# A change to a kernel

A Trainium2 kernel in raw Bass. Each change is traced through the code before it is run; then its result is given, and at the end why.

## The inputs

From the reference program:

~~~python
D_MODEL = 1024
BATCH = 1
SEQ = 512
DEPTH = 1
N_META = 16
BLOCK = 128
META_PAD = BLOCK - N_META
HEAD_DIM = 64
SB_HEADS = (D_MODEL // 2) // HEAD_DIM
RWKV_HEADS = (D_MODEL // 2) // HEAD_DIM
SB_WIDTH = SB_HEADS * HEAD_DIM
RWKV_WIDTH = RWKV_HEADS * HEAD_DIM
MIX_WIDTH = SB_WIDTH + RWKV_WIDTH
D_FF = 2816
W_LORA = 32
A_LORA = 32
G_LORA = 96
N_RWKV_COLS = 3 * RWKV_WIDTH + W_LORA + A_LORA + G_LORA
IN_COLS = 3 * SB_WIDTH + N_RWKV_COLS
RMS_EPS = 1e-6
LNX_EPS = 64e-5
GRID_W = 64
A_HEADS = 4
B_HEADS = 8
NA_ROWS_MAX = 8
NA_COLS = 16
C_HEADS = 8
C_KV_HEADS = 2
WINDOW = 128
T5_BUCKETS = 32
T5_MAX_DIST = 128
N_BRANCH = 3
BRANCH_W = 512
A_COLS = 3 * A_HEADS * 2 * HEAD_DIM
B_COLS = 3 * B_HEADS * HEAD_DIM
C_COLS = (C_HEADS + 2 * C_KV_HEADS) * HEAD_DIM
IN_COLS_2 = A_COLS + B_COLS + C_COLS
EPS = 1e-6
NEG = -1e30
_drawn_inputs = setup_inputs
def setup_inputs(seed=0):
    out = dict(first_inputs(seed))
    for name, value in second_inputs(seed + 1).items():
        if name != "x":
            out[name + "_2"] = value
    return out
def setup_inputs(seed=0):
    import zlib
    import numpy as np
    out = dict(_drawn_inputs(seed))
    spreads = {}
    factors = {'ffn1_norm': 4.651,
     'mix_norm': 2.909,
     'rwkv_w_up': 3.522,
     'rwkv_k_k': 20.167,
     'rwkv_k_a': 2.77,
     'rwkv_lnx_w': 21.291,
     'rwkv_lnx_b': 21.362,
     'ffn2_norm': 6.824,
     'lambda_q2_2': 4.614,
     'lambda_k2_2': 175.288,
     'subln_gain_2': 2.885,
     'sink_logits_2': 66.333,
     'norm_ffn2_2': 3.049}
    for name, (base, spread) in spreads.items():
        noise = np.random.default_rng([zlib.crc32(name.encode()), seed]).standard_normal(out[name].shape)
        drawn = base * np.exp(spread * noise) if base else spread * noise
        out[name] = __import__('jax').numpy.asarray(drawn.astype(out[name].dtype))
    for name, factor in factors.items():
        out[name] = (out[name] * factor).astype(out[name].dtype)
    return out
~~~

## The kernel

This version passes the check below. Parts that the changes do not touch are left out, as marked.

~~~python
import math
from contextlib import ExitStack
import numpy as np
import concourse.bass as bass
from concourse import mybir
F32 = mybir.dt.float32
F32R = mybir.dt.float32r
ALU = mybir.AluOpType
ACT = mybir.ActivationFunctionType
AX = mybir.AxisListType
D = 1024
DT = D // 128
NM, SEQ = 16, 512
L = NM + SEQ
HALF = L // 2
DFF = 2816
FT = DFF // 128
HD = 64
# ... lines 19 to 22 left out
CH = 64
# ... lines 24 to 29 left out
FRONT = CH - NM
LP = FRONT + L
VECS = {}
def _vec_columns():
    at = 0
    for name, n in [("ffn1_norm", 8), ("mix_norm", 8), ("ffn2_norm", 8), ("final_norm", 8),
                    ("mu", 12), ("mu_wa", 1), ("mu_g", 1), ("w0", 4), ("a0", 4), ("k_k", 4),
                    ("k_a", 4), ("r_k", 4), ("lnx_w", 4), ("lnx_b", 4), ("norm_ffn1_2", 8),
                    ("norm_mix_2", 8), ("norm_ffn2_2", 8), ("final_norm_2", 8), ("subln", 1),
                    ("lq1", 1), ("lk1", 1), ("lq2", 1), ("lk2", 1)]:
        VECS[name] = at
        at += n
    return at
# ... lines 43 to 49 stand in the diff
    + [f"level_{b}" for b in LEVELS])}
C_RESET = C_CHUNK + 64 * len(CHUNK)
C_COLMASK = C_RESET + L
NCONST = C_COLMASK + SEQ
def shape_constants():
    c = np.zeros((128, NCONST), np.float32)
    p, f = np.arange(128)[:, None], np.arange(128)[None, :]
    def put(name, m):
        c[:, CONSTS[name]:CONSTS[name] + 128] = m
# ... lines 59 to 64 stand in the diff
    s, t = p % CH, np.arange(CH)[None, :]
    put_chunk("neg_strict", np.where(s < t, -1.0, 0.0))
    put_chunk("strict", s < t)
    for name in ("incl", "incl_again"):
        put_chunk(name, s <= t)
    put_chunk("first_t", np.where((s // 2 == t // 2) & (s % 2 == 1) & (t % 2 == 0), -1.0, 0.0))
    put_chunk("first_u", np.where((s // 2 == t // 2) & (s % 2 == 0) & (t % 2 == 1), -1.0, 0.0))
    for name in ("ident", "ident_again"):
# ... lines 73 to 75 left out
    reset = np.ones(L, np.float32)
# ... lines 77 to 119 left out
def unit_places(dram):
    return {name: i for i, (name, _) in enumerate(weight_plan(dram))}
SEMAPHORES = (
    ["load", "cst", "eps", "small", "gate_up", "rows", "stored"]
    + [f"x{k}" for k in range(DT)] + [f"w_in{i}" for i in range(NR)]
    + ["w_hi", "w_lo", "w_used",
       "n_hi", "n_lo", "sq", "acc", "rsum", "root", "inv", "spread", "rt",
       "scaled", "silu", "h1", "h2", "h_hi", "h_lo", "added", "w_added", "normed",
       "qk", "v_out", "raw0", "sh_raw", "sh_diff", "sh_mix", "tanh",
       "sb_ends", "sb_z", "sb_keep", "sb_scan", "sb_diff", "sb_turn", "sb_pt", "sb_val", "sb_copy", "a_neg",
       "kn", "lora", "sig", "asig", "ksq", "lw", "ran", "dec", "dinv", "knorm", "am", "kp", "rk", "rkb", "kroot",
       "ends", "chi", "rho", "bonus", "guard", "rec", "kk", "kappa", "kap", "beta",
       "cleared", "scored", "nb", "xc", "fscored", "turned", "bcv", "t1", "tu", "xv", "vh",
# ... lines 133 to 147 stand in the diff
    def __init__(self, engine, sems):
        self.engine, self.sems, self.passed = engine, sems, {}
    def wait_ge(self, name, value):
        if value > self.passed.get(name, 0):
            self.passed[name] = value
            self.engine.wait_ge(self.sems[name], value + GOES_ON.get(name, ("", 0))[1])
def taken_in_turn(takes, slots):
    at = {}
    for i, (name, _) in enumerate(takes):
        at[name] = (i % slots, takes[i - slots][1] if i >= slots else ("load", 0))
# ... lines 158 to 209 left out
        for _ in range(pieces):
# ... lines 211 to 259 left out
def mixer_slots(order, count):
    wide, outs, probs, turns, stats = [], [], [], [], []
# ... lines 262 to 280 left out
def build(nc, dram, out):
    ctx = ExitStack()
    with ctx:
        S = {name: ctx.enter_context(nc.semaphore("s_" + name)) for name in SEMAPHORES}
# ... lines 285 to 288 left out
        def place(name, at, *shape, dtype=F32):
            n = -(-int(np.prod(shape)) // 8) * 8
            assert at % 8 == 0 and at + n <= total_cols, (name, at, n, total_cols)
            while name in names:
                name += "_"
            names.add(name)
            t = nc.alloc_sbuf_tensor_at(name, [128, *shape], dtype, offset=base + 4 * at)
            return t[tuple(slice(None) for _ in range(len(shape) + 1))], at + n
        X, at = place("X", 0, DT, L)
        WR, at = place("WR", at, NR, SLOT)
        WH, at = place("WH", at, NSPLIT, SLOT, dtype=F32R)
        WL, at = place("WL", at, NSPLIT, SLOT, dtype=F32R)
        CST, at = place("CST", at, NCONST)
        VEC, at = place("VEC", at, NVEC)
        RT, at = place("RT", at, L)
        TMP, at = place("TMP", at, 4, L)
        SM, at = place("SM", at, 64)
        ENDS, at = place("ENDS", at, 4, 1 + SEQ // CH)
        EPSV = SM[:, 62:64]
        RCOL = SM[:, 56:61]
        AT_N = at
        NHI, at = place("NHI", at, DT, L, dtype=F32R)
        NLO, at = place("NLO", at, DT, L, dtype=F32R)
        FREE = at
        ACC, _ = place("ACC", (total_cols - L) // 8 * 8, L)
        HH, at = place("HH", FREE, FT, L, dtype=F32R)
        HL, at = place("HL", at, FT, L, dtype=F32R)
        PS = ctx.enter_context(nc.psum_tensor("PS", [128, 8, 512], F32))
        bias_rows = nc.dram_tensor("bias_rows", [2, 12, NREL], F32).ap()
        Y, KEEP = place("Y", FREE, DT, L)
        QK, at = place("QK", KEEP, 8, L)
        V, at = place("V", at, 5, 512)
        AT_RKV = at
        GAP = AT_RKV - KEEP
        CHANNELS, at = place("CHANNELS", KEEP, GAP + 12 * LP)
        RKV = CHANNELS[:, GAP:].rearrange("p (a n) -> p a n", a=12)
        WA, at = place("WA", at, L)
        XG, AFTER_XG = place("XG", at, L)
        RAW, _ = place("RAW", AFTER_XG, 2, L + 1)
        LORA, _ = place("LORA", AFTER_XG + 4 * L, 2, 512)
        KEEPS, at = place("KEEPS", AT_N, 4, 1344)
        PROD, at = place("PROD", at, 1344)
        RENEW, at = place("RENEW", at, 1344)
        assert at <= FREE
        AFTER, _ = place("AFTER", AFTER_XG, 1792)
        TURNED = [TMP.rearrange("p a n -> p (a n)")[:, 0:1792], AFTER]
        KAPPA, BETA = (CHANNELS[:, 4 * LP * i:4 * LP * (i + 1)].rearrange("p (a n) -> p a n", a=4) for i in range(2))
        LORA_G, at = place("LORA_G", KEEP + 8 * LP, 512)
# ... lines 337 to 345 stand in the diff
        KAPPA_T, BETA_T = KAPPA[:, :, FRONT:LP], BETA[:, :, FRONT:LP]
        chunk_homes = []
        flat_tmp = TMP.rearrange("p a n -> p (a n)")
        def chunk_home(s, at, small):
            NB, at = place(f"NB{s}", at, 4, 2, CH)
            XC, at = place(f"XC{s}", at, 4, 2, CH)
            TU, at = place(f"TU{s}", at, 2, 4, CH)
            BCV, at = place(f"BCV{s}", at, 3, 4, HD)
            if small is None:
                rest = []
                for name in ("LT", "PM", "VH"):
                    t, at = place(f"{name}{s}", at, 4, CH)
# ... lines 358 to 363 left out
        at = chunk_home(0, AT_N, None)
        at = chunk_home(1, at, None)
        at = chunk_home(2, at, 0)
        assert at <= FREE
        at = chunk_home(3, AFTER_BONUS, 768)
        assert at <= (total_cols - L) // 8 * 8
        RS, SA = (flat_tmp[:, 1536 + 256 * i:1792 + 256 * i].rearrange("p (a n) -> p a n", a=4) for i in range(2))
        STT, _ = place("STT", KEEP + 8 * LP + 1024, 4, HD)
        CEN, at = place("CEN", AFTER_BONUS, 2, L)
        SQ2, at = place("SQ2", at, 2, L)
        MEAN, at = place("MEAN", at, 2, L)
        YHI, _ = place("YHI", KEEP, DT, L, dtype=F32R)
        YLO, _ = place("YLO", AT_RKV, DT, L, dtype=F32R)
        QK2, at = place("QK2", FREE, 22, L)
        VA, at = place("VA", at, 5, 512)
        VB, at = place("VB", at, 5, 512)
        VC, AFTER_V = place("VC", at, 5, 128)
        ROWS, at = place("ROWS", AFTER_V, 2, NREL)
        HOT, at = place("HOT", at, NREL)
        TAB, at = place("TAB", at, 12)
        WIN, at = place("WIN", at, NREL)
        Y2, _ = place("Y2", AFTER_V, 12, SEQ)
        YL, _ = place("YL", AFTER_V, 12, SEQ, dtype=F32R)
        YH, at = place("YH", FREE, 12, SEQ, dtype=F32R)
        MH, at = place("MH", at, DT, SEQ, dtype=F32R)
        ML, at = place("ML", at, DT, SEQ, dtype=F32R)
        assert at <= AFTER_V
        P, at = place("P", AT_N, 6, L)
        PT, at = place("PT", at, 2, 640)
        HANK, at = place("HANK", at, 2, 912)
        BIAS, at = place("BIAS", at, 4, L)
        RA, at = place("RA", at, 16)
        assert at <= FREE
        SINK = SM[:, 8:16]
        def cst(name, rows=128, cols=128):
            return CST[0:rows, CONSTS[name]:CONSTS[name] + cols]
        def vec(name, i=0, lo=0, hi=128):
            return VEC[lo:hi, VECS[name] + i:VECS[name] + i + 1]
        def pcols(pair, R, lo=0, hi=128):
# ... lines 403 to 405 left out
        def v2(t):
            return t.rearrange("p (a b) -> p a b", a=2)
        def two(pair):
            return PS[:, 2 * pair:2 * pair + 2, 0:HALF]
# ... lines 410 to 415 left out
        scale = HD ** -0.5
        def ffn_takes(f):
            s = FFN[f][5]
            takes = []
            for m in range(FT):
                takes.append((("gate", f, m), ("scaled", FT * f + m + 1)))
                if m == 0:
                    takes.append((("root", s), ("rt", ROOTS[s])))
                takes.append((("up", f, m), ("h1", FT * f + m + 1)))
            return takes + [(("down", f, m), ("added", DT * f + m + 1)) for m in range(DT)]
        def heads_takes(root, sem):
            first = [(("head", sem, 0), (sem, 1)), (("root", root), ("rt", ROOTS[root]))]
            return first + [(("head", sem, i), (sem, i + 1)) for i in range(1, 8)]
        def value_takes(name, copies, sem):
            return [((name, x), (sem, copies)) for x in range(3)]
        pair_of = taken_in_turn(
# ... lines 432 to 442 stand in the diff
            for name, sem in (("m1", "mean"), ("m2", "sdev"), ("ggate", "fin")):
                takes += [((name, c), (sem, c + 1)) for c in (2 * g, 2 * g + 1)]
        takes += [(("w_out", m), ("w_added", m + 1)) for m in range(DT)]
        takes += ffn_takes(1) + [(("root", 3), ("rt", ROOTS[3]))] + ffn_takes(2)
        takes += heads_takes(5, "qk2") + value_takes("a_v", 5, "v_out2")
        takes += [(("brow", x), ("rowc", 3)) for x in range(2)]
        takes += [(("head", "qk2", i), ("qk2", i + 1)) for i in range(8, 16)] + value_takes("b_v", 10, "v_out2")
        takes += [(("head", "qk2", i), ("qk2", i + 1)) for i in range(16, 22)] + value_takes("c_v", 15, "v_out2")
        takes += [(("lam",), ("lam", 3))]
        pair_of.update(taken_in_turn(takes, 4))
        takes = []
# ... lines 454 to 462 left out
        takes = square_tmp(0) + ffn_tmp(0) + square_tmp(1) + [(("shift", i), ("sh_mix", i + 1)) for i in range(14)]
# ... lines 464 to 495 left out
        def pe_product(e, q, pair_name, parts, halves, R, done, ready=None):
# ... lines 497 to 499 left out
            for name, n in parts:
# ... lines 501 to 503 left out
                for k in range(n):
# ... lines 505 to 507 left out
                    cols = slice(k * 128, k * 128 + 128)
# ... lines 509 to 527 left out
        def pe_spread(e, q, s, R):
            pair, _ = pair_of["root", s]
# ... lines 530 to 535 left out
        def act_root(e, q, s, R):
            pair, _ = pair_of["root", s]
# ... lines 538 to 540 left out
            e.activation(RCOL[:, first:5], PS[:, 2 * pair + 1, HALF + first:HALF + 5], ACT.Sqrt, bias=EPSV[:, 0:1],
                         scale=1.0 / D).then_inc(S["root"], 1)
        def act_spread(e, q, s, R):
            pair, _ = pair_of["root", s]
# ... lines 545 to 548 left out
        def dve_root(e, q, s, R):
            first = tiles_in(R)[0][0]
            q.wait_ge("root", s + 1)
            e.reciprocal(RCOL[:, first:5], RCOL[:, first:5]).then_inc(S["inv"], 1)
# ... lines 553 to 558 left out
        def dve_split(e, q, i):
            if i < len(plan):
                w = plan[i][1].shape[1]
                q.wait_ge("w_hi", i + 1)
                e.tensor_tensor(WL[:, i % NSPLIT, 0:w], WR[:, i % NR, 0:w],
                                WH[:, i % NSPLIT, 0:w].bitcast(F32), ALU.subtract).then_inc(S["w_lo"], 1)
        def act_square(e, q, s, k, R):
            if k == 0:
                q.wait_ge("rsum", s)
                e.activation(tcols(ACC, R), tcols(X[:, 0, :], R), ACT.Square).then_inc(S["sq"], 1)
            else:
                slot, free = tmp_of["sq", s, k]
                q.wait_ge(*free)
                e.activation(tcols(TMP[:, slot, :], R), tcols(X[:, k, :], R), ACT.Square).then_inc(S["sq"], 1)
        def pool_squares(e, q, s, R):
            for k in range(1, DT):
                slot, _ = tmp_of["sq", s, k]
                q.wait_ge("sq", DT * s + k + 1)
                q.wait_ge("acc", 7 * s + k - 1)
                e.tensor_tensor(tcols(ACC, R), tcols(ACC, R), tcols(TMP[:, slot, :], R),
                                ALU.add).then_inc(S["acc"], 1)
        def act_gained(e, q, gain, k, R):
            hi, x = tcols(NHI[:, k, :], R), tcols(X[:, k, :], R)
            e.activation(hi, x, ACT.Copy, scale=vec(gain, k)).then_inc(S["n_hi"], 1)
        def dve_gained(e, q, ng, gain, k, R):
            hi, lo, x = (tcols(t[:, k, :], R) for t in (NHI, NLO, X))
            q.wait_ge("n_hi", DT * ng + k + 1)
            e.scalar_tensor_tensor(out=lo, in0=x, scalar=vec(gain, k), in1=hi.bitcast(F32), op0=ALU.mult,
                                   op1=ALU.subtract).then_inc(S["n_lo"], 1)
# ... lines 588 to 601 left out
        def act_ffn(e, q, f, after):
            R, gate, up, down, ng, s = FFN[f]
            for m in range(FT):
                slot, _ = tmp_of["h", f, m]
# ... lines 606 to 621 left out
        def dve_ffn(e, q, f, after):
            R, gate, up, down, ng, s = FFN[f]
            for m in range(FT):
# ... lines 625 to 638 left out
                e.tensor_tensor(tt, tt, pcols(pair_of["up", f, m][0], R), ALU.mult).then_inc(S["h1"], 1)
# ... lines 640 to 642 left out
                e.tensor_tensor(tcols(HL[:, m, :], R), tt, tcols(HH[:, m, :], R).bitcast(F32),
                                ALU.subtract).then_inc(S["h_lo"], 1)
            for m in range(DT):
# ... lines 646 to 648 left out
                e.scalar_tensor_tensor(out=tcols(X[:, m, :], R), in0=pcols(pair_of["down", f, m][0], R), scalar=0.5,
                                       in1=tcols(X[:, m, :], R), op0=ALU.mult, op1=ALU.add).then_inc(S["added"], 1)
# ... lines 651 to 678 left out
        def act_values(e, q, name, cols, dst, s, done):
# ... lines 680 to 684 left out
            for t, (a, n) in enumerate(TOK):
                pair, _ = pair_of[name, t // 2]
                e.activation(dst[0:n, t, :], PS[0:n, 2 * pair + t % 2, 0:cols], ACT.Copy,
                             scale=RCOL[0:n, t:t + 1]).then_inc(S[done], 1)
        def dve_head(e, q, name, sem, i, dst, by, s):
            q.wait_ge("w_used", U[name] + 1)
            q.wait_ge("rt", ROOTS[s])
            e.scalar_tensor_tensor(out=tcols(dst, FULL), in0=pcols(pair_of["head", sem, i][0], FULL), scalar=by,
# ... lines 693 to 714 left out
        def dve_project_1(e, q):
# ... lines 716 to 725 left out
            for i, name in enumerate(shift_1):
                dve_split(e, q, U[name] + 2)
                if i < 12:
                    rows, mu, dst = 128, vec("mu", i), RKV[:, i, FRONT:LP]
                elif i == 12:
                    rows, mu, dst = 64, vec("mu_wa", 0, 0, 64), WA[0:64, :]
                else:
                    rows, mu, dst = 96, vec("mu_g", 0, 0, 96), XG[0:96, :]
# ... lines 734 to 736 left out
                e.tensor_tensor(v2(RAW[0:rows, r, 1:L + 1]), pcols(pair_of["shift", i][0], FULL, 0, rows),
                                tcols(RT[0:rows, :], FULL), ALU.mult).then_inc(S["sh_raw"], 1)
# ... lines 739 to 741 left out
                e.tensor_tensor(TMP[0:rows, slot, :], RAW[0:rows, r, 0:L], RAW[0:rows, r, 1:L + 1],
                                ALU.subtract).then_inc(S["sh_diff"], 1)
                q.wait_ge("sh_diff", i + 1)
                e.scalar_tensor_tensor(out=dst, in0=TMP[0:rows, slot, :], scalar=mu, in1=RAW[0:rows, r, 1:L + 1],
                                       op0=ALU.mult, op1=ALU.add).then_inc(S["sh_mix"], 1)
# ... lines 747 to 757 left out
        def pe_breaking(e, q):
# ... lines 759 to 761 left out
            for kind, p, x, y in sb_order:
                if kind == "z":
                    first = 6 * p + 2 * x
                    q.wait_ge("sb_keep", first - 2)
                    for i, at, a, b in sb_parts[x]:
                        for half in range(2):
                            rows = slice(HD * half, HD * half + HD)
# ... lines 769 to 771 left out
                    for half in range(2):
# ... lines 773 to 775 left out
                        last.then_inc(S["sb_z"], 1)
# ... lines 777 to 800 left out
        def act_breaking(e, q):
            q.wait_ge("sh_mix", 14)
            e.activation(WA[0:32, :], WA[0:32, :], ACT.Tanh).then_inc(S["tanh"], 1)
            e.activation(XG[0:96, :], XG[0:96, :], ACT.Sigmoid).then_inc(S["tanh"], 1)
            for kind, p, x, y in sb_order:
                if kind == "z":
                    for half in range(2):
                        n, h = 6 * p + 2 * x + half, 2 * p + half
                        a, b = sb_spans[x]
                        q.wait_ge("sb_z", n + 1)
                        q.wait_ge("sb_turn", 4 * (h - 3))
                        e.activation(KEEPS[:, h % 4, a:b], PS[:, n % 4, 0:b - a], ACT.Sigmoid,
                                     scale=-1.0).then_inc(S["sb_keep"], 1)
                if kind == "t":
                    n = 8 * p + 4 * x + y
                    w = 128 * len(sb_groups[y])
                    rows, at = (NM, 0) if y == 0 else (128, sb_place[y - 1])
# ... lines 818 to 821 left out
        def dve_breaking(e, q):
# ... lines 823 to 826 left out
            for h in range(NH):
# ... lines 828 to 830 left out
                e.tensor_tensor_scan(PROD[:, ::-1], KEEPS[:, h % 4, ::-1], RENEW[:, ::-1], 0.0, ALU.mult,
                                     ALU.add).then_inc(S["sb_scan"], 1)
# ... lines 833 to 835 left out
                e.tensor_tensor(KEEPS[:, h % 4, 0:1343], PROD[:, 1:1344], PROD[:, 0:1343],
                                ALU.subtract).then_inc(S["sb_diff"], 1)
# ... lines 838 to 841 left out
            e.memset(RENEW, 0.0).then_inc(S["sb_ends"], 1)
            for k, at in enumerate((143, 415, 943, 1343)):
                q.wait_ge("sb_ends", k + 1)
                e.memset(RENEW[:, at:at + 1], 1.0).then_inc(S["sb_ends"], 1)
        def wide(e, pair, lhs, rhs):
# ... lines 847 to 938 stand in the diff
            e.dma_start(LORA[32:64, 1, :], dram["a_up"]).then_inc(S["small"], 16)
            q.wait_ge("sb_copy", 4)
            e.dma_start(LORA_G[0:96, :], dram["g_up"]).then_inc(S["gate_up"], 16)
            e.memset(KAPPA[:, :, 0:FRONT], 0.0).then_inc(S["cleared"], 1)
            q.wait_ge("cleared", 1)
            e.memset(BETA[:, :, 0:FRONT], 0.0).then_inc(S["cleared"], 1)
            q.wait_ge("cleared", 2)
            e.memset(RKV[:, :, 0:FRONT], 0.0).then_inc(S["cleared"], 1)
# ... lines 947 to 966 stand in the diff
        for c, k in mixed_order:
            if k == 0:
                chunk_takes += [(("nb", c), ("nb", c + 1)), (("xc", c), ("xc", c + 1))]
            if k == 1:
                tus += 1
                tu_at[c, 0] = tus
                two_takes.append((("tus", c), ("t1", c + 1)))
                chunk_takes += [(("tr", c, 0), ("bcv", 2 * c + 1)), (("tr", c, 1), ("bcv", 2 * c + 2))]
            if k == 2:
                chunk_takes.append((("xv", c), ("vh", c + 1)))
# ... lines 977 to 993 left out
        def chunk_const(name, n=1):
            m = CST[:, CHUNK[name]:CHUNK[name] + CH * n]
            return m.unsqueeze(1).broadcast_to([128, 4, CH * n])
        heads_in_turn = [(p, slice(HD * half, HD * half + HD), slice(HD - HD * half, 2 * HD - HD * half))
                         for p in range(4) for half in range(2)]
        def wide_of_pairs(t):
# ... lines 1000 to 1007 stand in the diff
                tok = slice(CH * c, CH * c + CH)
                S0 = ST[:, c % 2]
                if k == 0:
                    for name, left, sem in (("nb", BETA, "scored"), ("xc", CHI, "scored")):
                        bank, free = chunk_bank[name, c]
                        q.wait_ge(*free)
                        for p, f, u in heads_in_turn:
                            last = e.matmul(PS[f, bank, 128 * p:128 * p + 128].rearrange("p (w n) -> p w n", w=2),
                                            left[f, p, tok], BOTH[f, :, LP * p + CH * c:LP * p + CH * c + CH],
# ... lines 1017 to 1108 left out
        def act_rwkv(e, q):
            for c, k in mixed_order:
# ... lines 1111 to 1127 left out
                if k == 14:
                    q.wait_ge("solved", c + 1)
                    q.wait_ge("outs", c - 1)
                    e.activation(SA, four(chunk_bank["solve", c][0]), ACT.Copy, scale=-1.0).then_inc(S["sa"], 1)
                if k == 15 and c > 0:
                    t0 = NM + CH * (c - 1)
                    q.wait_ge("outs", c)
                    e.activation(Y[:, 4:8, t0:t0 + CH], four(chunk_bank["outs", c][0]), ACT.Copy).then_inc(S["yb"], 1)
        def dve_rwkv(e, q):
            for c, k in mixed_order:
# ... lines 1138 to 1145 left out
                if k == 1:
# ... lines 1147 to 1150 left out
                    e.tensor_tensor(TU, PS[:, bank:bank + 2, 0:256].rearrange("p w (a n) -> p w a n", a=4),
                                    mask.unsqueeze(2).broadcast_to([128, 2, 4, CH]), ALU.mult).then_inc(S["t1"], 1)
                    q.wait_ge("t1", c + 1)
                    ident = CST[:, CHUNK["ident"]:CHUNK["ident"] + CH].unsqueeze(1).broadcast_to([128, 8, CH])
                    both = TU.rearrange("p w a n -> p (w a) n")
                    e.tensor_tensor(both, both, ident, ALU.add).then_inc(S["tu"], 1)
                if 3 <= k < 13 and k % 2 == 0:
# ... lines 1158 to 1161 left out
                    if x < 4:
                        both = TU.rearrange("p w a n -> p w (a n)")
                        e.tensor_tensor(both, both, PS[:, bank:bank + 2, 0:256], ALU.add).then_inc(S["tu"], 1)
                    else:
                        e.tensor_tensor(TU[:, 1], TU[:, 1], four(bank + 1), ALU.add).then_inc(S["tu"], 1)
                if k == 13:
                    q.wait_ge("ks", c + 1)
                    q.wait_ge("vh", c + 1)
                    e.tensor_tensor(RS, four(chunk_bank["ks", c][0]), VH, ALU.add).then_inc(S["rs"], 1)
                if k == 15:
                    q.wait_ge("updated", c + 1)
                    e.tensor_tensor(STT, four(chunk_bank["update", c][0]), ST[:, c % 2], ALU.add).then_inc(S["grown"], 1)
# ... lines 1174 to 1177 left out
        def pool_rwkv(e, q):
            q.wait_ge("rho", 4)
# ... lines 1180 to 1190 left out
        def pe_head_norm(e, q):
            for y, c in steps_6:
                yt = Y[:, 4 + c, NM:L]
                if y == 0:
# ... lines 1195 to 1198 left out
                    across(e, pair, cst("pair_ones"), yt).then_inc(S["m1"], 1)
                if y == 2:
# ... lines 1201 to 1203 left out
                    across(e, pair, cst("pair_ones"), SQ2[:, c % 2, NM:L]).then_inc(S["m2"], 1)
                if y == 4:
# ... lines 1206 to 1208 left out
                    across(e, pair, LORA_G[0:96, 128 * c:128 * c + 128], XG[0:96, NM:L]).then_inc(S["gated"], 1)
        def act_head_norm(e, q):
# ... lines 1211 to 1214 left out
            for y, c in steps_6:
                i, yt = c % 2, Y[:, 4 + c, NM:L]
                if y == 1:
                    q.wait_ge("m1", c + 1)
                    q.wait_ge("fin", c - 1)
                    e.activation(MEAN[:, i, NM:L], PS[:, 2 * pair_of["m1", c][0], 0:SEQ], ACT.Copy,
                                 scale=1.0 / HD).then_inc(S["mean"], 1)
                if y == 2:
                    q.wait_ge("cen", c + 1)
                    e.activation(SQ2[:, i, NM:L], CEN[:, i, NM:L], ACT.Square).then_inc(S["csq"], 1)
                if y == 3:
                    q.wait_ge("m2", c + 1)
                    e.activation(MEAN[:, i, NM:L], PS[:, 2 * pair_of["m2", c][0], 0:SEQ], ACT.Sqrt, bias=EPSV[:, 1:2],
                                 scale=1.0 / HD).then_inc(S["sdev"], 1)
# ... lines 1229 to 1231 left out
        def dve_head_norm(e, q):
            for c in range(4):
                q.wait_ge("y_hi", c + 1)
                e.tensor_tensor(YLO[:, c, NM:L], Y[:, c, NM:L], YHI[:, c, NM:L].bitcast(F32),
                                ALU.subtract).then_inc(S["y_lo"], 1)
            for y, c in steps_6:
                i, yt = c % 2, Y[:, 4 + c, NM:L]
                if y == 2:
                    q.wait_ge("mean", c + 1)
                    e.tensor_tensor(CEN[:, i, NM:L], yt, MEAN[:, i, NM:L], ALU.subtract).then_inc(S["cen"], 1)
                if y == 4:
                    q.wait_ge("sdev", c + 1)
                    e.reciprocal(MEAN[:, i, NM:L], MEAN[:, i, NM:L]).then_inc(S["srec"], 1)
                    q.wait_ge("srec", c + 1)
                    e.scalar_tensor_tensor(out=CEN[:, i, NM:L], in0=CEN[:, i, NM:L], scalar=vec("lnx_w", c),
                                           in1=MEAN[:, i, NM:L], op0=ALU.mult, op1=ALU.mult).then_inc(S["nt1"], 1)
                    q.wait_ge("nt1", c + 1)
                    e.scalar_tensor_tensor(out=CEN[:, i, NM:L], in0=CEN[:, i, NM:L], scalar=vec("lnx_b", c),
                                           in1=BONUS[:, c, NM:L], op0=ALU.add, op1=ALU.add).then_inc(S["nt2"], 1)
                    q.wait_ge("nt2", c + 1)
                    q.wait_ge("gated", c + 1)
                    e.tensor_tensor(yt, CEN[:, i, NM:L], PS[:, 2 * pair_of["ggate", c][0], 0:SEQ], ALU.mult).then_inc(S["fin"], 1)
                if y == 5:
                    q.wait_ge("y_hi", 4 + c + 1)
                    e.tensor_tensor(YLO[:, 4 + c, NM:L], yt, YHI[:, 4 + c, NM:L].bitcast(F32),
                                    ALU.subtract).then_inc(S["y_lo"], 1)
# ... lines 1258 to 1266 left out
        def dve_out(e, q, name, gain, ng, first):
            for m in range(DT):
                dve_split(e, q, U[name, m] + 2)
                q.wait_ge("w_used", U[name, m] + 1)
                e.tensor_tensor(X[:, m, NM:L], PS[:, 2 * pair_of[name, m][0], 0:SEQ], X[:, m, NM:L],
                                ALU.add).then_inc(S["w_added"], 1)
# ... lines 1273 to 1375 left out
        def pe_mixers(e, q):
# ... lines 1377 to 1379 left out
            for u, s in order:
# ... lines 1381 to 1407 left out
                if tail_of(u, s) == 1:
                    rows, first, v_of, _ = values_of(u)
# ... lines 1410 to 1419 left out
                if kind == "roots" and s == 3:
# ... lines 1421 to 1423 left out
                    for g in range(4):
                        slot, _ = tmp_of["roots", g]
# ... lines 1426 to 1446 left out
        def act_mixers(e, q):
            for u, s in order:
# ... lines 1449 to 1464 left out
                if kind == "roots" and s == 4:
                    q.wait_ge("vr_sum", 1)
                    e.activation(RA, PS[:, 6 + outs_of[u][0], 0:16], ACT.Sqrt, bias=EPSV[:, 0:1],
                                 scale=1.0 / 128).then_inc(S["vr_root"], 1)
# ... lines 1469 to 1474 left out
        def dve_soft(e, q, u, x):
            kind, h, i = u
            pair, _ = wide_of[u, x if kind == "a" else 0]
# ... lines 1478 to 1506 left out
        def dve_mixers(e, q):
            q.wait_ge("small", 112)
            for u, s in order:
# ... lines 1510 to 1521 left out
                    e.tensor_tensor(column(c1, 2), column(c1, 2), SM[:, 4:5], ALU.mult).then_inc(S["a_nl"], 1)
# ... lines 1523 to 1537 left out
                if tail_of(u, s) == 2:
                    rows, _, _, tile = values_of(u)
# ... lines 1540 to 1800 left out
def layout(i):
# ... lines 1802 to 1807 left out
    def put(name, cols):
        vecs[:cols.shape[0], VECS[name]:VECS[name] + cols.shape[1]] = cols
# ... lines 1810 to 1839 left out
    for n, at in (("a", 0), ("b", 1536)):
# ... lines 1841 to 1851 left out
    rows = np.stack([rpb[:, :, 63 - c:127 - c] for c in range(64)], axis=1)
# ... lines 1853 to 1865 left out
~~~

## The check

Each version is built for the chip and then run in the instruction-level simulator with its race detector on. The run must end, and the outputs must be finite and agree with the reference within bounds. A version can fail by a data race, a semaphore race, a deadlock, NaN or inf, wrong values, a read of memory that it has not written, or a refusal by the build. The simulator fills memory that was never written with NaN and refuses most reads of bytes that still belong to an earlier tile.

## Change 1, to the kernel above

~~~diff
--- before.py
+++ after.py
@@ -43,7 +43,7 @@
 NVEC = _vec_columns()
 LEVELS = [2, 4, 8, 16, 32]
 CONSTS = {name: 128 * i for i, name in enumerate(
-    ["ident", "ones", "pair_ones", "sb_mask"])}
+    ["ident", "ones", "pair_ones", "sb_mask", "head_of", "of_head_0", "of_head_1", "of_head_2", "of_head_3"])}
 C_CHUNK = 128 * len(CONSTS)
 CHUNK = {name: C_CHUNK + 64 * i for i, name in enumerate(
     ["neg_strict", "incl", "strict", "incl_again", "first_t", "first_u", "ident", "ident_again"]
@@ -59,6 +59,9 @@
     put("ident", p == f)
     put("ones", 1)
     put("pair_ones", p // CH == f // CH)
+    put("head_of", f % 32 == 2 * (f // 32) + p // CH)
+    for i in range(4):
+        put(f"of_head_{i}", p % 32 == 2 * i + f // CH)
     put("sb_mask", np.where(f == 127, -NEG, np.where(f < p, 0.0, NEG)))
     def put_chunk(name, m):
         c[:, CHUNK[name]:CHUNK[name] + CH] = m
@@ -133,15 +136,15 @@
        "lt", "half", "pm", "corner", "ks", "rs", "solved", "sa", "updated", "outs", "grown", "state", "yb",
        "y_hi", "y_lo",        "rowc", "lam",
               "hank0", "hank1", "rpb0", "rpb1", "rpb2", "rpb3", "bias"])
-GOES_ON = {"m1": ("lora", 8), "m2": ("knorm", 4), "gated": ("rkb", 4), "a_z": ("sb_z", 24),
+GOES_ON = {"m1": ("lora", 8), "m2": ("knorm", 5), "gated": ("rkb", 4), "a_z": ("sb_z", 24),
            "a_turn": ("sb_turn", 32), "a_val": ("sb_val", 4), "vr_sum": ("turned", 18),
            "vn_sp": ("fscored", 9), "brow": ("xv", 9), "mean": ("sig", 4), "csq": ("asig", 4),
            "sdev": ("ksq", 4), "a_exp": ("sb_keep", 24), "a_sexp": ("tanh", 2), "a_pt": ("sb_pt", 32),
            "vr_sq": ("dec", 4), "vr_root": ("dinv", 4), "g_sig": ("bcv", 18), "m_hi": ("vh", 9),
-           "yh": ("kroot", 4), "cen": ("kn", 4), "srec": ("lw", 4), "nt1": ("ran", 4), "nt2": ("am", 4),
+           "yh": ("kroot", 1), "cen": ("kn", 1), "srec": ("lw", 0), "nt1": ("ran", 4), "nt2": ("am", 4),
            "fin": ("kp", 4), "a_sum": ("sb_scan", 8), "a_top": ("sb_diff", 8),
            "a_y": ("rk", 4), "a_den": ("chi", 4), "a_inv": ("rho", 4), "a_scl": ("bonus", 4),
-           "a_nl": ("guard", 4), "vr_inv": ("rec", 4), "vn": ("kk", 4), "yl": ("ends", 8),
+           "a_nl": ("guard", 1), "vr_inv": ("rec", 1), "vn": ("kk", 4), "yl": ("ends", 4),
            "g_scaled": ("nb", 9), "g_prod": ("xc", 9), "g_sum": ("t1", 9), "m_lo": ("rs", 9),
            "qk2": ("qk", 8), "v_out2": ("v_out", 5)}
 class Waits:
@@ -337,9 +340,10 @@
         ST, at = place("ST", at, 2, 4, HD)
         assert at <= AT_RKV
         BOTH = CHANNELS[:, 0:2 * GAP].rearrange("p (w n) -> p w n", w=2)
+        KROOT, _ = place("KROOT", AFTER_XG + 4 * L + 1024, HALF)
         BONUS, AFTER_BONUS = place("BONUS", AFTER_XG, 4, L)
         DEC, at = place("DEC", AT_N, 4, L)
-        T, at = place("T", at, 2, 6, L)
+        T, at = place("T", at, 12, L)
         assert at <= FREE
         RHO, CHI, VV = RKV[:, 0:4, :], RKV[:, 4:8, :], RKV[:, 8:12, :]
         RHO_T, CHI_T, VV_T = (t[:, :, FRONT:LP] for t in (RHO, CHI, VV))
@@ -432,11 +436,10 @@
             ffn_takes(0) + heads_takes(1, "qk") + value_takes("in_v", 5, "v_out")
             + [(("shift", i), ("sh_raw", i + 1)) for i in range(14)], 4)
         takes = []
-        for g in range(2):
-            for c in (2 * g, 2 * g + 1):
-                takes += [(("lora", c, 0), ("sig", c + 1)), (("lora", c, 1), ("asig", c + 1))]
-            takes += [(("ss", c), ("kroot", c + 1)) for c in (2 * g, 2 * g + 1)]
-            takes += [(("bs", c), ("bonus", c + 1)) for c in (2 * g, 2 * g + 1)]
+        for c in range(4):
+            takes += [(("lora", c, 0), ("sig", c + 1)), (("lora", c, 1), ("asig", c + 1))]
+        takes.append((("ss",), ("kroot", 1)))
+        takes += [(("ksp", c), ("kk", c + 1)) for c in range(4)] + [(("bs", c), ("bonus", c + 1)) for c in range(4)]
         pair_of.update(taken_in_turn(takes, 4))
         takes = []
         for g in range(2):
@@ -847,92 +850,95 @@
             for a in range(2):
                 last = e.matmul(PS[:, 2 * pair + a, 0:HALF], lhs, rhs[:, a * HALF:(a + 1) * HALF], start=True, stop=True)
             return last
-        steps_4 = [(y, c) for g in range(2) for y in range(4) for c in (2 * g, 2 * g + 1)]
-        PREP = [[T[:, c % 2, i, :] for i in range(6)] for c in range(4)]
+        PREP = [[T[:, 3 * c + i, :] for i in range(3)] for c in range(4)]
         def pe_prepare(e, q):
             q.wait_ge("sb_copy", 4)
-            for y, c in steps_4:
-                LW, SIG, KN, INV, SQ, A = PREP[c]
-                cols = slice(128 * c, 128 * c + 128)
-                if y == 0:
-                    q.wait_ge("small", 32)
-                    q.wait_ge("tanh", 1)
-                    for x in range(2):
-                        pair, free = pair_of["lora", c, x]
-                        q.wait_ge(*free)
-                        wide(e, pair, LORA[32 * x:32 * x + 32, x, cols],
-                             WA[32 * x:32 * x + 32, :]).then_inc(S["lora"], 1)
-                if y == 1:
-                    pair, free = pair_of["ss", c]
+            q.wait_ge("small", 32)
+            q.wait_ge("tanh", 1)
+            for c in range(4):
+                for x in range(2):
+                    pair, free = pair_of["lora", c, x]
                     q.wait_ge(*free)
-                    q.wait_ge("ksq", c + 1)
-                    wide(e, pair, cst("pair_ones"), SQ).then_inc(S["knorm"], 1)
-                if y == 2:
-                    pair, free = pair_of["bs", c]
-                    q.wait_ge(*free)
-                    q.wait_ge("rk", c + 1)
-                    wide(e, pair, cst("pair_ones"), KAPPA_T[:, c, :]).then_inc(S["rkb"], 1)
+                    wide(e, pair, LORA[32 * x:32 * x + 32, x, 128 * c:128 * c + 128],
+                         WA[32 * x:32 * x + 32, :]).then_inc(S["lora"], 1)
+            pair, free = pair_of["ss",]
+            q.wait_ge(*free)
+            for k in range(4):
+                q.wait_ge("ksq", k + 1)
+                for a in range(2):
+                    last = e.matmul(PS[32 * a:32 * a + 32, 2 * pair, 0:HALF], cst("head_of")[:, 32 * k:32 * k + 32],
+                                    TMP[:, k, a * HALF:(a + 1) * HALF], start=k == 0, stop=k == 3)
+            last.then_inc(S["knorm"], 1)
+            q.wait_ge("rec", 1)
+            for c in range(4):
+                pair, free = pair_of["ksp", c]
+                q.wait_ge(*free)
+                for a in range(2):
+                    rows = slice(32 * a, 32 * a + 8)
+                    last = e.matmul(PS[:, 2 * pair + a, 0:HALF], cst(f"of_head_{c}")[rows, :], KROOT[rows, :],
+                                    start=True, stop=True)
+                last.then_inc(S["knorm"], 1)
+            for c in range(4):
+                pair, free = pair_of["bs", c]
+                q.wait_ge(*free)
+                q.wait_ge("rk", c + 1)
+                wide(e, pair, cst("pair_ones"), KAPPA_T[:, c, :]).then_inc(S["rkb"], 1)
         def act_prepare(e, q):
             q.wait_ge("sb_copy", 4)
-            for y, c in steps_4:
-                LW, SIG, KN, INV, SQ, A = PREP[c]
-                if y == 0:
-                    q.wait_ge("beta", c - 1)
-                    q.wait_ge("lora", 2 * c + 1)
-                    e.activation(v2(SIG), two(pair_of["lora", c, 0][0]), ACT.Sigmoid,
-                                 bias=vec("w0", c)).then_inc(S["sig"], 1)
-                    q.wait_ge("lora", 2 * c + 2)
-                    e.activation(v2(A), two(pair_of["lora", c, 1][0]), ACT.Sigmoid,
-                                 bias=vec("a0", c)).then_inc(S["asig"], 1)
-                    q.wait_ge("kn", c + 1)
-                    e.activation(SQ, KN, ACT.Square).then_inc(S["ksq"], 1)
-                if y == 1:
-                    q.wait_ge("ran", c + 1)
-                    e.activation(DEC[:, c, :], SIG, ACT.Exp).then_inc(S["dec"], 1)
-                    e.activation(INV, SIG, ACT.Exp, scale=-1.0).then_inc(S["dinv"], 1)
-                if y == 2:
-                    q.wait_ge("knorm", c + 1)
-                    e.activation(v2(LW), two(pair_of["ss", c][0]), ACT.Sqrt).then_inc(S["kroot"], 1)
+            for c in range(4):
+                e.activation(TMP[:, c, :], CHI_T[:, c, :], ACT.Square, scale=vec("k_k", c)).then_inc(S["ksq"], 1)
+            q.wait_ge("kn", 1)
+            for c in range(4):
+                SIG, A, KN = PREP[c]
+                q.wait_ge("lora", 2 * c + 1)
+                e.activation(v2(SIG), two(pair_of["lora", c, 0][0]), ACT.Sigmoid, bias=vec("w0", c)).then_inc(S["sig"], 1)
+                q.wait_ge("lora", 2 * c + 2)
+                e.activation(v2(A), two(pair_of["lora", c, 1][0]), ACT.Sigmoid, bias=vec("a0", c)).then_inc(S["asig"], 1)
+            q.wait_ge("knorm", 1)
+            e.activation(KROOT[0:64, :], PS[0:64, 2 * pair_of["ss",][0], 0:HALF], ACT.Sqrt).then_inc(S["kroot"], 1)
+            for c in range(4):
+                SIG, A, KN = PREP[c]
+                q.wait_ge("asig", c + 1)
+                e.activation(KAPPA_T[:, c, :], A, ACT.Identity, bias=SM[:, 16 + c:17 + c],
+                             scale=vec("k_a", c)).then_inc(S["am"], 1)
+                q.wait_ge("ran", c + 1)
+                e.activation(DEC[:, c, :], KN, ACT.Exp, scale=-math.exp(-0.5)).then_inc(S["dec"], 1)
+                e.activation(SIG, KN, ACT.Exp, scale=math.exp(-0.5)).then_inc(S["dinv"], 1)
         def dve_prepare(e, q):
             q.wait_ge("sb_copy", 4)
-            for y, c in steps_4:
-                LW, SIG, KN, INV, SQ, A = PREP[c]
+            e.tensor_scalar(SM[:, 16:20], VEC[:, VECS["k_a"]:VECS["k_a"] + 4], -1.0, 1.0, ALU.mult,
+                            ALU.add).then_inc(S["kn"], 1)
+            for c in range(4):
+                SIG, A, KN = PREP[c]
+                q.wait_ge("sig", c + 1)
+                e.tensor_tensor_scan(KN, CST[:, C_RESET:C_RESET + L], SIG, 0.0, ALU.mult, ALU.add).then_inc(S["ran"], 1)
+            q.wait_ge("kroot", 1)
+            e.tensor_scalar(KROOT[0:64, :], KROOT[0:64, :], 1e-12, None, ALU.max).then_inc(S["guard"], 1)
+            q.wait_ge("guard", 1)
+            e.reciprocal(KROOT[0:64, :], KROOT[0:64, :]).then_inc(S["rec"], 1)
+            for c in range(4):
+                SIG, A, KN = PREP[c]
                 part = KAPPA_T[:, c, :]
-                if y == 0:
-                    q.wait_ge("beta", c - 1)
-                    e.tensor_scalar(KN, CHI_T[:, c, :], vec("k_k", c), None, ALU.mult).then_inc(S["kn"], 1)
-                if y == 1:
-                    q.wait_ge("sig", c + 1)
-                    e.tensor_scalar(LW, SIG, -math.exp(-0.5), None, ALU.mult).then_inc(S["lw"], 1)
-                    q.wait_ge("lw", c + 1)
-                    e.tensor_tensor_scan(SIG, CST[:, C_RESET:C_RESET + L], LW, 0.0, ALU.mult,
-                                         ALU.add).then_inc(S["ran"], 1)
-                    q.wait_ge("asig", c + 1)
-                    e.tensor_scalar(part, A, 1.0, vec("k_a", c), ALU.subtract, ALU.mult).then_inc(S["am"], 1)
-                    q.wait_ge("am", c + 1)
-                    e.scalar_tensor_tensor(out=CHI_T[:, c, :], in0=part, scalar=1.0, in1=CHI_T[:, c, :], op0=ALU.add,
-                                           op1=ALU.mult).then_inc(S["kp"], 1)
-                    q.wait_ge("kp", c + 1)
-                    e.scalar_tensor_tensor(out=part, in0=RHO_T[:, c, :], scalar=vec("r_k", c), in1=CHI_T[:, c, :],
-                                           op0=ALU.mult, op1=ALU.mult).then_inc(S["rk"], 1)
-                if y == 2:
-                    q.wait_ge("dec", c + 1)
-                    e.tensor_copy(ENDS[:, c, 0:1], DEC[:, c, NM - 1:NM]).then_inc(S["ends"], 1)
-                    e.tensor_copy(ENDS[:, c, 1:], DEC[:, c, NM + CH - 1:L:CH]).then_inc(S["ends"], 1)
-                    q.wait_ge("dinv", c + 1)
-                    q.wait_ge("rk", c + 1)
-                    e.tensor_tensor(CHI_T[:, c, :], CHI_T[:, c, :], INV, ALU.mult).then_inc(S["chi"], 1)
-                    e.tensor_tensor(RHO_T[:, c, :], RHO_T[:, c, :], DEC[:, c, :], ALU.mult).then_inc(S["rho"], 1)
-                    q.wait_ge("rkb", c + 1)
-                    e.tensor_tensor(v2(BONUS[:, c, :]), v2(VV_T[:, c, :]), two(pair_of["bs", c][0]),
-                                    ALU.mult).then_inc(S["bonus"], 1)
-                if y == 3:
-                    q.wait_ge("kroot", c + 1)
-                    e.tensor_scalar(LW, LW, 1e-12, None, ALU.max).then_inc(S["guard"], 1)
-                    q.wait_ge("guard", c + 1)
-                    e.reciprocal(LW, LW).then_inc(S["rec"], 1)
-                    q.wait_ge("rec", c + 1)
-                    e.tensor_tensor(KN, KN, LW, ALU.mult).then_inc(S["kk"], 1)
+                q.wait_ge("knorm", c + 2)
+                q.wait_ge("dinv", c + 1)
+                e.scalar_tensor_tensor(out=v2(KN), in0=v2(CHI_T[:, c, :]), scalar=vec("k_k", c),
+                                       in1=two(pair_of["ksp", c][0]), op0=ALU.mult, op1=ALU.mult).then_inc(S["kk"], 1)
+                q.wait_ge("kk", c + 1)
+                q.wait_ge("am", c + 1)
+                e.tensor_tensor(CHI_T[:, c, :], part, CHI_T[:, c, :], ALU.mult).then_inc(S["kp"], 1)
+                q.wait_ge("kp", c + 1)
+                e.scalar_tensor_tensor(out=part, in0=RHO_T[:, c, :], scalar=vec("r_k", c), in1=CHI_T[:, c, :],
+                                       op0=ALU.mult, op1=ALU.mult).then_inc(S["rk"], 1)
+            for c in range(4):
+                SIG, A, KN = PREP[c]
+                q.wait_ge("dec", c + 1)
+                e.tensor_copy(ENDS[:, c, :], DEC[:, c, NM - 1:L:CH]).then_inc(S["ends"], 1)
+                q.wait_ge("rk", c + 1)
+                e.tensor_tensor(CHI_T[:, c, :], CHI_T[:, c, :], SIG, ALU.mult).then_inc(S["chi"], 1)
+                e.tensor_tensor(RHO_T[:, c, :], RHO_T[:, c, :], DEC[:, c, :], ALU.mult).then_inc(S["rho"], 1)
+                q.wait_ge("rkb", c + 1)
+                e.tensor_tensor(v2(BONUS[:, c, :]), v2(VV_T[:, c, :]), two(pair_of["bs", c][0]),
+                                ALU.mult).then_inc(S["bonus"], 1)
         def pool_prepare(e, q):
             q.wait_ge("sh_mix", 14)
             e.dma_start(LORA[0:32, 0, :], dram["w_up"]).then_inc(S["small"], 16)
@@ -947,20 +953,19 @@
             q.wait_ge("cleared", 3)
             e.memset(ST[:, 0], 0.0).then_inc(S["cleared"], 1)
             q.wait_ge("cleared", 4)
-            for y, c in steps_4:
-                LW, SIG, KN, INV, SQ, A = PREP[c]
-                if y == 3:
-                    q.wait_ge("kk", c + 1)
-                    q.wait_ge("beta", c)
-                    e.tensor_tensor(KAPPA_T[:, c, 1:L], DEC[:, c, 0:L - 1], KN[:, 1:L], ALU.mult).then_inc(S["kappa"], 1)
-                    q.wait_ge("kappa", 3 * c + 1)
-                    e.tensor_copy(KAPPA_T[:, c, 0:1], KN[:, 0:1]).then_inc(S["kappa"], 1)
-                    q.wait_ge("kappa", 3 * c + 2)
-                    e.tensor_copy(KAPPA_T[:, c, NM:L:CH], KN[:, NM:L:CH]).then_inc(S["kappa"], 1)
-                    q.wait_ge("kappa", 3 * c + 3)
-                    e.tensor_tensor(A, A, KN, ALU.mult).then_inc(S["kap"], 1)
-                    q.wait_ge("kap", c + 1)
-                    e.tensor_tensor(BETA_T[:, c, :], A, INV, ALU.mult).then_inc(S["beta"], 1)
+            for c in range(4):
+                SIG, A, KN = PREP[c]
+                q.wait_ge("kk", c + 1)
+                q.wait_ge("am", c + 1)
+                e.tensor_tensor(A, A, KN, ALU.mult).then_inc(S["kap"], 1)
+                q.wait_ge("kap", c + 1)
+                e.tensor_tensor(BETA_T[:, c, :], A, SIG, ALU.mult).then_inc(S["beta"], 1)
+                q.wait_ge("rkb", c + 1)
+                e.tensor_tensor(KAPPA_T[:, c, 1:L], DEC[:, c, 0:L - 1], KN[:, 1:L], ALU.mult).then_inc(S["kappa"], 1)
+                q.wait_ge("kappa", 3 * c + 1)
+                e.tensor_copy(KAPPA_T[:, c, 0:1], KN[:, 0:1]).then_inc(S["kappa"], 1)
+                q.wait_ge("kappa", 3 * c + 2)
+                e.tensor_copy(KAPPA_T[:, c, NM:L:CH], KN[:, NM:L:CH]).then_inc(S["kappa"], 1)
         mixed_order = [(c, r - 4 * c) for r in range(4 * 8 + 16) for c in range(9) if 0 <= r - 4 * c < 16]
         chunk_takes, two_takes, tu_at = [], [], {}
         pm_at, tus = {}, 0
@@ -1000,8 +1005,8 @@
             return t.rearrange("p a w n -> p a (w n)")
         def pe_rwkv(e, q):
             q.wait_ge("beta", 4)
+            q.wait_ge("kappa", 12)
             q.wait_ge("bonus", 4)
-            q.wait_ge("kk", 4)
             q.wait_ge("cleared", 4)
             for c, k in mixed_order:
                 NB, XC, TU, BCV, LT, PM, VH = chunk_homes[c % 4]
~~~

### Trace

1. Hunks in order.
- Constants: `CONSTS` gains `head_of` and `of_head_0..3`, so CST grows by 640 columns.
- `shape_constants` fills them.
- `GOES_ON`: knorm 5, kroot 1, kn 1, lw 0, guard 1, rec 1, ends 4.
- Buffers: KROOT is placed at `AFTER_XG + 4 * L + 1024`, and T becomes 12 rows of L.
- PSUM takes: lora×8, ss×1, ksp×4, bs×4.
- The PE, ACT, DVE and Pool prepare bodies are rewritten. They touch TMP, KROOT, SM[:,16:20], SIG/A/KN, KAPPA, CHI, DEC and ENDS.
- The Pool loop issues beta before kappa. `pe_rwkv` waits `kappa` 12 in place of `kk` 4.

2. Constants. For column f = 32k+j, `head_of` is 1 where j = 2k + p//64. Matmul k therefore puts the two head sums of channel tile k in output rows 2k and 2k+1, and zeros elsewhere. After k = 0..3, rows 0–7 hold eight sums and rows 8–31 hold zero. `of_head_c` is 1 where p%32 = 2c + f//64, which picks rows 2c and 2c+1 and spreads each over 64 output partitions. With base 32a, `rows = slice(32 * a, 32 * a + 8)` contains both. The maps are inverse and the values agree.

3. Space. DEC at 4L plus T at 12L is 16L, the same total as 2·6·L. KROOT takes 264 columns starting just after LORA (2·512), at AFTER_BONUS+1024, and ends at AFTER_BONUS+1288. CEN, SQ2 and MEAN reach AFTER_BONUS+3168, so KROOT does not extend the layout. The growth is CST's 640 columns, 2560 bytes. NR, NSPLIT, SLOT and `total_cols` are in left-out lines, so the total cannot be formed. Offsets stay multiples of 8. This remains a small open risk.

4. PSUM slots with i%4: lora(0,0)=0 … lora(3,1)=3, ss (i=8)=0, ksp0..3=1,2,3,0, bs0..3=1,2,3,0. Frees:
- ss waits sig 3; ksp0 asig 3, ksp1 sig 4, ksp2 asig 4.
- ksp3 waits kroot 1, the read of the ss bank.
- bs0..3 wait kk 1..4.

Each is the reader of the pair four takes earlier. The key `("ss",)` matches `pair_of["ss",]`.

5. Does interleaving a=0 and a=1 in one bank break accumulation? Both write bank 2·pair with `start=k == 0`. Outputs are partitions 0–31 and 32–63, which are different quadrants. The Trainium skill's PSUM page says the start flag clears only the bank in quadrants written, and groups in different quadrants are independent. With M=32 each covers one quadrant exactly, so all 64 rows that ACT reads are written. For ksp, the two row tiles (partitions 0 and 32) write banks 2·pair and 2·pair+1, so different row tiles do not share a bank there. KROOT rows 0:64 are written before the K=8 reads.

6. Deadlock walk. DVE issues kn 1 first. ACT does four squares, passes kn, then does sig/asig 1..4 while PE makes lora; lora(2,0) needs sig 1, which needs only lora 1. PE's ss needs sig 3 and ksq 4, and gives knorm 1. ACT gives kroot 1. DVE has done four scans (sig 1..4), then guard and rec. PE's ksp0..2 follow rec, and ksp3 has kroot. Meanwhile ACT gives am, then dec and dinv once ran c+1 is in. DVE trip c waits knorm c+2: 2, 3, 4, 5 against 1+4 increments. Then kk, kp, rk; PE's bs gives rkb, and DVE and Pool finish. No cycle.

7. TMP: `TMP[:, c, :]` is overwritten by squares. Who still reads it? TURNED[0] covers its first 1792 columns, read by PE values. ACT has `q.wait_ge("sb_copy", 4)`, the copies of the last values, and waited sh_mix 14 earlier for the shift users. The exact PE lines of the breaking are left out; the name and the wait point to all reads finished. The PE reads of squares end before knorm 1, long before chunk homes reuse TMP.

8. KN carries the scan, then kk. Scan writes it; ACT waits `ran` c+1 and reads it for dec and dinv. DVE overwrites it after `dinv` c+1. Is the dec read covered? It precedes dinv on ACT, whose queue is strict FIFO by the Trainium skill's PSUM page. SIG is read by scan, overwritten by dinv after ran, and read by chi and beta, both behind dinv. A is read by am; Pool overwrites it after `am` c+1. With 12 rows no row is shared between values of c, so the removed beta c−1 waits have nothing to protect.

9. CHI: squares read it; kp writes it after knorm c+2, and PE's knorm 1 followed ksq 4. kk is waited before kp, and rk before chi. KAPPA: ACT writes am, DVE waits am, overwrites with rk after kp, PE reads after rk, and Pool overwrites after rkb. Pool reads DEC behind kk, hence dinv, hence the earlier dec. The first KAPPA copy waits kappa 3c+1, the second 3c+2; c=3 ends at 12. PE then waits beta 4, kappa 12 and bonus 4. DVE issues bonus last, behind chi and rho, and kk is implied by kap.

10. Algebra. k_a·A + (1−k_a) equals (A−1)·k_a + 1. SM[:,16:20] holds 1−k_a, and ACT waits kn 1. Printed SM users are 4, 8:16, 56:61 and 62:64. The scan of sigmoids with the factor moved into Exp scale is linear, resets included. kk is k·k_k times the spread reciprocal; the squares use the same k_k. Unused rows become 1e12, finite, and are not read.

11. ENDS: 15:528:64 gives 15, 79, …, 527, nine elements, equal to 1+512/64. Increments are 4, matching `("ends", 4)`. Readers in the left-out chunk lines sit behind `rho` 4, which DVE issues after ends.

12. Shared semaphores. Is `am`, now incremented by ACT, safe with nt2 incremented by DVE from 4? DVE has passed am 4 before its first nt2, and Pool passed am 4 before beta 4, which the chunk work waits for. A wait at 5 thus has all four ACT increments behind it. kn 1, kroot 1, guard 1, rec 1 and lw 0 match their new counts, and the other unchanged counts still total 4 or 8.

13. Operands: kk has one PSUM input (ksp) and one SBUF. bonus likewise. Pool touches only SBUF. Scale and bias are [128,1] columns, apart from the float scales of the two `Exp` activations. KROOT operations start at partition 0. Legal.

14. Weighing. No fault follows from the printed lines. The riskiest new access is DVE's overwrite of KN while ACT's exponentials read it, closed by `q.wait_ge("dinv", c + 1)`. The residue is 2560 bytes of CST against an unseen limit, and the changed engine behind `am`. The forecast is a pass.

Verdict before the run: it passes the check (chance of passing: 84 in 100).

### Result

The version passed the check. It also gave the right result on a Trainium2 chip.

## Why change 1 passed

A near version deadlocked:

~~~text
DeadlockException: Deadlock detected!
simulate(): machine quiescent with 44 timeline(s) still parked — deadlock:
  core 0 I-1132: parked on SemWait { wait: SyncWait { sync_type: semaphore, id: 178, ant_name: Some("s_kk"), wait_mode: sem_ge_imm, wait_value: Some(1), wait_reg: None }, receive_overhead_ns: 8 }
  core 0 I-2102: parked on SemWait { wait: SyncWait { sync_type: semaphore, id: 158, ant_name: Some("s_lora"), wait_mode: sem_ge_imm, wait_value: Some(6), wait_reg: None }, receive_overhead_ns: 8 }
[cut]
~~~

From that version to this one:

~~~diff
--- before.py
+++ after.py
@@ -439,6 +439,5 @@
         for c in range(4):
             takes += [(("lora", c, 0), ("sig", c + 1)), (("lora", c, 1), ("asig", c + 1))]
-            if c == 0:
-                takes.append((("ss",), ("kroot", 1)))
+        takes.append((("ss",), ("kroot", 1)))
         takes += [(("ksp", c), ("kk", c + 1)) for c in range(4)] + [(("bs", c), ("bonus", c + 1)) for c in range(4)]
         pair_of.update(taken_in_turn(takes, 4))
@@ -863,13 +862,12 @@
                     wide(e, pair, LORA[32 * x:32 * x + 32, x, 128 * c:128 * c + 128],
                          WA[32 * x:32 * x + 32, :]).then_inc(S["lora"], 1)
-                if c == 0:
-                    pair, free = pair_of["ss",]
-                    q.wait_ge(*free)
-                    for k in range(4):
-                        q.wait_ge("ksq", k + 1)
-                        for a in range(2):
-                            last = e.matmul(PS[32 * a:32 * a + 32, 2 * pair, 0:HALF], cst("head_of")[:, 32 * k:32 * k + 32],
-                                            TMP[:, k, a * HALF:(a + 1) * HALF], start=k == 0, stop=k == 3)
-                    last.then_inc(S["knorm"], 1)
+            pair, free = pair_of["ss",]
+            q.wait_ge(*free)
+            for k in range(4):
+                q.wait_ge("ksq", k + 1)
+                for a in range(2):
+                    last = e.matmul(PS[32 * a:32 * a + 32, 2 * pair, 0:HALF], cst("head_of")[:, 32 * k:32 * k + 32],
+                                    TMP[:, k, a * HALF:(a + 1) * HALF], start=k == 0, stop=k == 3)
+            last.then_inc(S["knorm"], 1)
             q.wait_ge("rec", 1)
             for c in range(4):
~~~

The easiest place to break is where the `ss` sum sits in PE's order and in the four-pair rotation. ACT runs all eight sigmoids before `e.activation(KROOT[0:64, :], ...)`, so `kroot` can rise only after `lora` 8.

Here `takes.append((("ss",), ("kroot", 1)))` follows the eight lora takes. `ss` is take 8, on pair 0, freed by `sig` 3. The only take that waits for `kroot` 1 is `ksp` 3 (take 12), and PE issues it after every lora product. No sigmoid therefore depends on `kroot`.

In the near version `ss` was take 2, on pair 2. Take 6, `("lora", 2, 1)`, reuses pair 2 and so waits for `kroot` 1; it is also the sixth `lora` increment. ACT, at `q.wait_ge("lora", 2 * c + 2)` with c = 2, waits for `lora` 6 before it can reach the `KROOT` activation. PE waits for ACT and ACT for PE.

The message shows the `s_lora` wait at 6. PE's wait on `kroot` is not among the printed lines; it follows from the code. The `s_kk` wait at 1 is likely Pool's first trip, a follower of the cycle. The deciding rule comes from the code: `taken_in_turn` frees a slot by the take four places earlier, and each engine issues its waits in program order.

The trace in hindsight. The forecast was right. Steps 4 and 6 decided it: the recount gives `ss` at take 8 freed by `sig` 3, `ksp` 3 at take 12 freed by `kroot` 1, and `knorm` waits of 2 to 5 against five increments.

Step 3 is false in "the same total as 2·6·L": 2·6·L is 12L, the old and new size of T alone, and 16L is reached only with DEC; its conclusion that this space does not grow holds. Step 13 is false in "KROOT operations start at partition 0": the PE reads with a = 1 start at partition 32, as step 5 had said.

Steps 7 and 11 rested partly on left-out lines, for the last `TMP` readers and the `ENDS` readers, and step 3 could not form the total. The pass settles that the 2560 added bytes per partition fit, and the run reported no race over `TMP`, `ENDS` or the `am` semaphore.

To carry over. When a new product joins a rotation of PSUM slots, find the take that reuses its slot and check that the engine freeing it does not first, in its own program order, wait for that later take's result.
